# A change to a kernel

A Trainium2 kernel in raw Bass. Each change is traced through the code before it is run; then its result is given, and at the end why.

## The inputs

From the reference program:

~~~python
D_MODEL = 1024
BATCH = 1
SEQ = 256
DEPTH = 2
NORM_EPS = 1e-6
GLA_HEADS = 4
GLA_DV = D_MODEL // 8
GLA_DK = GLA_DV // 2
GLA_LOWRANK = 16
GLA_TAU = 16.0
GLA_CHUNK = 64
NSA_HEADS = 8
NSA_KV_GROUPS = 2
NSA_HEAD_DIM = D_MODEL // 16
CMP_BLOCK = 32
CMP_STRIDE = 16
CMP_HIDDEN = 4 * NSA_HEAD_DIM
SEL_BLOCK = 64
N_SELECT = 8
WINDOW = 512
Q_BLOCK = 128
D_INNER = 2 * D_MODEL
SSM_HEAD_DIM = 64
SSM_HEADS = D_INNER // SSM_HEAD_DIM
SSM_GROUPS = 4
SSM_STATE = 128
CONV_K = 4
SSM_CHUNK = 64
CONV_CH = D_INNER + 2 * SSM_GROUPS * SSM_STATE
FFN_DENSE = ((8 * D_MODEL // 3 + 127) // 128) * 128
N_EXPERTS = 8
TOP_K = 2
FFN_EXPERT = 7 * D_MODEL // 2
N_EVEN = (DEPTH + 1) // 2
N_ODD = DEPTH // 2
HYB_SPLITS = (GLA_HEADS * GLA_DK, GLA_HEADS * GLA_DK, GLA_HEADS * GLA_DV, GLA_LOWRANK, GLA_HEADS * GLA_DV,
              NSA_HEADS * NSA_HEAD_DIM, 6 * NSA_KV_GROUPS * NSA_HEAD_DIM, 3 * NSA_HEADS)
HYB_IN = sum(HYB_SPLITS)
SSM_SPLITS = (D_INNER, CONV_CH, SSM_HEADS)
def setup_inputs(seed=0):
    out = dict(first_inputs(seed))
    for name, value in second_inputs(seed + 1).items():
        if name != "x":
            out[name + "_2"] = value
    return out
def setup_inputs(seed=0):
    import zlib
    import numpy as np
    out = dict(_drawn_inputs(seed))
    spreads = {}
    factors = {'gla_gk_bias': 5.297,
     'nsa_cmp_pe': 4.675,
     'ssm_conv_b': 4.262,
     'ssm_d': 2.986,
     'pre_norm_gain_2': 2.835,
     'post_norm_gain_2': 3.711,
     'b_ada_2': 2.973}
    for name, (base, spread) in spreads.items():
        noise = np.random.default_rng([zlib.crc32(name.encode()), seed]).standard_normal(out[name].shape)
        drawn = base * np.exp(spread * noise) if base else spread * noise
        out[name] = __import__('jax').numpy.asarray(drawn.astype(out[name].dtype))
    for name, factor in factors.items():
        out[name] = (out[name] * factor).astype(out[name].dtype)
    return out
~~~

## The kernel

This version passes the check below. Parts that the changes do not touch are left out, as marked.

~~~python
import math
import numpy as np
import concourse.bass as bass
from concourse import mybir
from contextlib import ExitStack
F32 = mybir.dt.float32
F32R = mybir.dt.float32r
I32 = mybir.dt.int32
ALU = mybir.AluOpType
ACT = mybir.ActivationFunctionType
AX = mybir.AxisListType
D = 1024
T = 256
NT = 2
KD = 8
EPS = 1e-6
# ... lines 17 to 19 left out
HALF = 2048
# ... lines 21 to 37 left out
    at, out = 0, {}
# ... lines 39 to 46 left out
    at, out = 0, {}
# ... lines 48 to 53 left out
class Program:
# ... lines 55 to 76 left out
    def put(self, name, build, waits, signal=True):
        if signal:
            self.count[name] += 1
        self.queue[name].append((flat(waits), build, (self.sem[name], 1) if signal else None))
# ... lines 81 to 83 left out
    def dve(self, build, *waits):
        return self.put("vector", build, waits)
# ... lines 86 to 89 left out
    def dma(self, name, channel, out, in_, *waits):
        channel[1] += 16
        self.queue[name].append((flat(waits), lambda e: e.dma_start(out, in_), (channel[0], 16)))
# ... lines 93 to 95 left out
    def fence(self):
        marks = [(self.sem[n], self.count[n]) for n in self.NAMES[:4]]
        for n in self.NAMES[:4]:
            self.queue[n].append((flat(marks), None, None))
        return marks
# ... lines 101 to 133 left out
class Slots:
    def __init__(self, bufs):
        self.bufs, self.last, self.at = bufs, [[] for _ in bufs], 0
    def take(self):
        i = self.at % len(self.bufs)
        self.at += 1
        return i, self.bufs[i], self.last[i]
    def give(self, i, *tokens):
        self.last[i] = list(tokens)
class Ring:
    def __init__(self, P, slots, order):
        self.P, self.slots, self.order = P, slots, order
        self.asked, self.ready = [], {}
# ... lines 147 to 154 left out
        src, width = self.order[n]
        self.ready[n] = self.P.dma("sync", self.chan[i], self.slots[i][:, 0:width], src, after)
    def next(self, src, width=HALF):
        n = len(self.asked)
        self.asked.append((src, width))
        return n, self.slots[n % len(self.slots)], self.ready.get(n)
    def done(self, n, *tokens):
        self.load(n + len(self.slots), list(tokens))
class Split:
    def __init__(self, P, ring, high, low, order):
        self.P, self.ring, self.high, self.low, self.order = P, ring, high, low, order
        self.asked, self.ready, self.free = [], {}, [None] * len(high)
        self.made, self.raw, self.first = 0, None, []
    def make(self, src, width, part):
        P, i = self.P, self.made % len(self.high)
# ... lines 170 to 180 left out
        self.ready[self.made] = [a, b]
        self.made += 1
    def next(self, src, width, part):
        m = len(self.asked)
        self.asked.append((src, width, part))
        if self.order is None:
            self.make(src, width, part)
        elif m == 0:
            for k in range(len(self.high)):
                self.make(*self.order[k])
        i = m % len(self.high)
        return m, (self.high[i][:, 0:width // 2], self.low[i][:, 0:width // 2]), self.ready[m]
    def done(self, m, *tokens):
        self.free[m % len(self.high)] = list(tokens)
        if self.order is not None and m + len(self.high) < len(self.order):
            self.make(*self.order[m + len(self.high)])
class Reload:
    def __init__(self, P, slots):
        self.P, self.slots, self.n = P, slots, 0
        self.chan = [P.channel(f"s_r{i}") for i in range(len(slots))]
        self.free = [None for _ in slots]
    def next(self, src, width=HALF):
        i = self.n % len(self.slots)
        self.n += 1
        return i, self.slots[i], self.P.dma("sync", self.chan[i], self.slots[i][:, 0:width], src, self.free[i])
    def done(self, i, *tokens):
        self.free[i] = list(tokens)
# ... lines 208 to 215 left out
def build_model(nc, d, out, ctx):
    CL, CW = const_layout()
# ... lines 218 to 223 left out
    X = sb("X", [128, NT, D])
# ... lines 225 to 233 left out
    st = sb("st", [128, 64])
# ... lines 235 to 243 left out
    def schedule(pairs, order):
        P = Program(nc, ctx, sems)
        def C(name):
            a, w = CL[name]
            return cst[:, a:a + w]
        def V(name):
            a, w = PL[name]
            return par[:, a:a + w]
# ... lines 252 to 257 left out
            def get(self, *shape):
                n = int(np.prod(shape))
                assert self.at + n <= ARENA, (self.at, n)
                ap = arena[:, self.at:self.at + n]
                self.at += n
                if len(shape) == 2:
                    ap = ap.rearrange("p (a b) -> p a b", b=shape[1])
                elif len(shape) == 3:
                    ap = ap.rearrange("p (a b c) -> p a b c", b=shape[1], c=shape[2])
                return ap
        AR = Arena()
        head = P.dma("sync", P.channel("s_head"), par[:, :], d["par"])
        ring = Ring(P, ring_mem, order)
        split = Split(P, ring, split_hi, split_lo, pairs)
        first = P.channel("s_first")
        for dst, src in ((X[:, :, :], d["x"].rearrange("(t p) n -> p t n", p=128)), (cst[:, :], d["cst"]), (small[:, :], d["small"]),
                         (postok[:, :], d["pos"]), (d_dtw[:, :, :], d["dtw"])):
# ... lines 275 to 279 left out
        cmp2 = small[:, 0:256].rearrange("p (j h n) -> p j h n", j=2, h=2)
        gkup = small[0:16, 256:512]
        rows32 = small[:, 512:608].rearrange("p (a n) -> p a n", a=3)
        PB = Slots(banks)
# ... lines 284 to 292 left out
        def copy_on(which, out_, in_, *waits):
            if which == 0:
                return P.dve(lambda e: e.tensor_copy(out_, in_), *waits)
            return P.act(lambda e: e.activation(out_, in_, ACT.Copy), *waits)
        def tt(out_, a, b, op, *waits):
            return P.dve(lambda e: e.tensor_tensor(out_, a, b, op), *waits)
        def stt(out_, a, s, b, op0, op1, *waits):
            return P.dve(lambda e: e.scalar_tensor_tensor(out=out_, in0=a, scalar=s, in1=b, op0=op0, op1=op1), *waits)
        def ts(out_, a, s1, s2, op0, op1, *waits):
            if op1 is None:
                return P.dve(lambda e: e.tensor_scalar(out_, a, s1, None, op0), *waits)
            return P.dve(lambda e: e.tensor_scalar(out_, a, s1, s2, op0, op1), *waits)
        def recip(out_, a, *waits):
            return P.dve(lambda e: e.reciprocal(out_, a), *waits)
        def actf(out_, in_, f, *waits, bias=0.0, scale=1.0, accum=None):
            if accum is None:
                return P.act(lambda e: e.activation(out_, in_, f, bias=bias, scale=scale), *waits)
            return P.act(lambda e: e.activation(out_, in_, f, bias=bias, scale=scale, accum_out=accum), *waits)
        def mm(out_, a, b, start, stop, *waits, signal=False):
            return P.pe(lambda e: e.matmul(out_, a, b, start=start, stop=stop, skip_group_check=True),
                        *waits, signal=signal)
        def tr(out_, in_, n, *waits):
            return P.pe(lambda e: e.transpose(out_, in_, ident[0:n, 0:n]), *waits)
        def rsqrt(y, v, t0, *waits):
            a = actf(t0, v, ACT.Ln, *waits)
            a = actf(y, t0, ACT.Exp, a, scale=-0.5)
            b = tt(t0, y, v, ALU.mult, a)
            b = tt(t0, t0, y, ALU.mult, b)
            b = ts(t0, t0, -0.5, 1.5, ALU.mult, ALU.add, b)
            return tt(y, y, t0, ALU.mult, b)
# ... lines 323 to 373 left out
        def bg(n=2):
            for _ in range(n):
                if left:
                    left.pop(0)()
# ... lines 378 to 393 left out
        def row_bc(dst, cols, n, *waits):
            toks = []
            for c in range(0, n, 4):
                m = min(4, n - c)
                bi, bank, free = PB.take()
                for j in range(m):
                    tok = mm(bank[:, j * 128:(j + 1) * 128], cols[:, c + j:c + j + 1].broadcast_to([128, 128]), ident, True, True,
                             free, *waits, signal=(j == m - 1))
                toks.append(copy_on(1, dst[:, c * 128:(c + m) * 128], bank[:, 0:m * 128], tok))
                PB.give(bi, toks[-1])
            return toks
        def norm_mod(i):
# ... lines 406 to 408 left out
            toks = [actf(xn[:, t, :], X[:, t, :], ACT.Square, accum=ss[:, t:t + 1]) for t in range(NT)]
# ... lines 410 to 412 left out
            done = []
            for t in range(NT):
                x1 = ts(xn[:, t, :], X[:, t, :], y[:, t:t + 1], None, ALU.mult, None, b)
                for h in range(2):
# ... lines 417 to 421 left out
                    ends = []
                    for j in range(4):
                        k = 4 * h + j
                        o_, i_ = full[:, j, :], bank[:, j * 128:(j + 1) * 128]
# ... lines 426 to 432 left out
                    c1 = actf(hi, full, ACT.Copy, ends)
                    c2 = tt(lo, full, hi, ALU.subtract, c1)
# ... lines 435 to 441 left out
        def mm3(out_, a, b, start, stop, *waits, signal=False):
            mm(out_, a[0], b[0], start, False, *waits)
            mm(out_, a[0], b[1], False, False)
            return mm(out_, a[1], b[0], False, stop, signal=signal)
        def item(src, n, outs, *waits):
            for quarter in range(4):
                half, part = quarter // 2, quarter % 2
                if part == 0:
                    bg(1)
                m, w, ready = split.next(src[:, half * 4 * n:(half + 1) * 4 * n], 4 * n, part)
                wv = [x_.rearrange("p (k n) -> p k n", k=2) for x_ in w]
                for o_, t, c, width, first in outs:
                    for kk in range(2):
                        k = 2 * quarter + kk
                        wp = [x_[:, kk, c:c + width] for x_ in wv]
                        if t is None:
                            hp = [x_[:, k, :] for x_ in (hH, hL)]
                            tok = mm3(o_, wp, hp, k == 0 and first, k == 7, ready, *waits, signal=(kk == 1))
                        else:
                            hp = [x_[:, k, t * 128:(t + 1) * 128] for x_ in (hH, hL)]
                            tok = mm3(o_, hp, wp, k == 0 and first, k == 7, ready, *waits, signal=(kk == 1))
                split.done(m, tok)
            return tok
        def silu_(dst, src, tmp, *waits):
            return actf(dst, src, ACT.Silu, *waits)
        def turn(src, dst, n, *waits, scale=None):
            ends = []
            for k in range(0, n, 2):
                bi, bank, free = PB.take()
                for j in range(2):
                    for t in range(NT):
                        p = tr(bank[:, j * 256 + t * 128:j * 256 + (t + 1) * 128],
                               src[:, t, (k + j) * 128:(k + j + 1) * 128], 128, free, *waits)
                i_ = bank[:, :].rearrange("p (a b) -> p a b", a=2)
                if isinstance(dst, tuple):
                    hi, lo = (v_[:, k:k + 2, :] for v_ in dst)
                    t1 = actf(hi, i_, ACT.Copy, p)
# ... lines 479 to 487 left out
        def out_proj(pieces, tiles, src, *waits):
            H = Hold(4)
            for k in range(tiles):
                it, part = k // 2, k % 2
                half = src[it // 2, :, HALF * (it % 2):HALF * (it % 2) + HALF]
                m, w, ready = split.next(half, HALF, part)
                for t in range(NT):
                    for c in range(2):
                        tok = mm3(H.bufs[2 * t + c][:, :], [v_[:, k % 8, t * 128:(t + 1) * 128] for v_ in pieces[k // 8]],
                                  [x_[:, c * 512:(c + 1) * 512] for x_ in w], k == 0, k == tiles - 1, ready,
                                  H.last[2 * t + c], *waits, signal=(t == 1 and c == 1))
# ... lines 499 to 510 left out
        def attend(branches, pairs, finish):
            pbuf = Slots([AR.get(2, 256) for _ in range(4)])
            tbuf = Slots([AR.get(512) for _ in range(3)])
            mbuf = Slots([AR.get(2) for _ in range(4)])
# ... lines 515 to 517 left out
            H = Hold(2)
            def scores(i):
                bg(1)
# ... lines 521 to 524 left out
                pi, p, pfree = pbuf.take()
                mi, mx, mfree = mbuf.take()
                for j in range(2):
                    h = pairs[g][j]
                    tok = mm(bank[:, j * 256:j * 256 + nk], qT(h)[:, t * 128:(t + 1) * 128], kT(h)[:, 0:nk], True, True,
                             free, signal=(j == 1))
                ends = []
                for j in range(2):
                    h = pairs[g][j]
                    ends.append(stt(p[:, j, 0:nk], table[:, t * 256:t * 256 + nk], slope(h), bank[:, j * 256:j * 256 + nk],
                                    ALU.mult, ALU.add, tok, pfree))
                PB.give(bi, *ends)
                r = P.dve(lambda e: e.tensor_reduce(mx, p[:, :, 0:nk], AX.X, ALU.max, negate=True), ends, mfree)
                sums = sbuf[2 * b + t]
                es = [actf(p[:, j, 0:nk], p[:, j, 0:nk], ACT.Exp, r, bias=mx[:, j:j + 1], accum=sums[:, pairs[g][j]:pairs[g][j] + 1])
                      for j in range(2)]
                mbuf.give(mi, *es)
                stt_[i] = (pi, p, es)
            def turns(i):
                b, t, g = work[i]
                pi, p, es = stt_[i]
# ... lines 546 to 548 left out
                for j in range(2):
                    for s in range(t + 1):
                        tok = tr(bank[:, n * 128:(n + 1) * 128], p[:, j, s * 128:(s + 1) * 128], 128, es, free)
                        n += 1
                pbuf.give(pi, tok)
                cp = copy_on(i % 2, pT[:, 0:n * 128], bank[:, 0:n * 128], tok, tfree)
                PB.give(bi, cp)
                stt_[i] = (ti, pT, cp, es)
            def values(i):
                b, t, g = work[i]
                ti, pT, cp, es = stt_.pop(i)
                v = branches[b][2]
                ob = H.bufs[t]
                n = 0
                for j in range(2):
                    for s in range(t + 1):
                        h = pairs[g][j]
                        tok = mm(ob[:, h * 64:(h + 1) * 64], pT[:, n * 128:(n + 1) * 128], v(h, s), s == 0, s == t,
                                 cp, H.last[t], signal=True)
                        n += 1
                tbuf.give(ti, tok)
                if g == 3:
                    H.last[t] = finish(b, t, ob, sbuf[2 * b + t], [tok] + es)
            pipeline(len(work), (scores, turns, values), 2)
            H.back()
        def hybrid():
            norm_mod(0)
            start_phase()
            qa = AR.get(2, T)
            ka = AR.get(2, T)
            va = AR.get(NT, 512)
            ra = AR.get(NT, 512)
            qb = AR.get(4, T)
            kc2 = AR.get(2, T)
            vc2 = AR.get(2, T)
            kslc = AR.get(T)
            kwin = AR.get(T)
            vs = AR.get(NT, 256)
            lrT = AR.get(T)
            gb = AR.get(NT, 24)
            mix = AR.get(NT, D)
            off = [0]
            def hyb_item(m, outs, *waits):
                at = off[0]
                off[0] += 8 * m
                return item(d["hyb_w_in"][:, at:at + 8 * m], m, outs, *waits)
            def feat4():
                got = [PB.take() for _ in range(4)]
                p = hyb_item(512, [(g_[1][:, 0:256], None, 128 * j, 128, True) for j, g_ in enumerate(got)], [g_[2] for g_ in got])
                return got, p
            got, p = feat4()
            for j, (bi, bank, _) in enumerate(got):
                PB.give(bi, copy_on(j % 2, (qa if j < 2 else ka)[:, j % 2, :], bank[:, 0:256], p))
            for dst in (va, ra):
                got = [PB.take() for _ in range(NT)]
                p = hyb_item(512, [(g_[1][:, :], t, 0, 512, True) for t, g_ in enumerate(got)], [g_[2] for g_ in got])
                for t, (bi, bank, _) in enumerate(got):
                    PB.give(bi, copy_on(t, dst[:, t, :], bank[:, :], p))
            got, p = feat4()
            for j, (bi, bank, _) in enumerate(got):
                PB.give(bi, ts(qb[:, j, :], bank[:, 0:256], 0.125, None, ALU.mult, None, p))
            got, p = feat4()
            for j, (bi, bank, _) in enumerate(got):
                if j < 2:
                    dst = kc2 if j == 0 else vc2
                    ends = []
                    for g in range(2):
                        ends.append(copy_on(j, dst[0:64, g, :], bank[64 * g:64 * g + 64, 0:256], p))
                        ends.append(copy_on(j, dst[64:128, g, 0:255], bank[64 * g:64 * g + 64, 1:256], p))
                    PB.give(bi, *ends)
                else:
                    PB.give(bi, copy_on(j % 2, (kslc if j == 2 else kwin)[:, :], bank[:, 0:256], p))
            lr = AR.get(NT, 16)
            got = [PB.take() for _ in range(NT)]
            p = hyb_item(296, [(g_[1][:, 0:296], t, 0, 296, True) for t, g_ in enumerate(got)], [g_[2] for g_ in got])
            for t, (bi, bank, _) in enumerate(got):
                e1 = copy_on(1, vs[:, t, :], bank[:, 0:256], p)
                e2 = copy_on(1, lr[:, t, :], bank[:, 256:272], p)
                a = actf(gb[:, t, :], bank[:, 272:296], ACT.Exp, p, scale=-1.0)
                PB.give(bi, e1, e2, a)
                a = ts(gb[:, t, :], gb[:, t, :], 1.0, None, ALU.add, None, a)
                recip(gb[:, t, :], gb[:, t, :], a)
                bi, bank, free = PB.take()
                q = tr(bank[0:16, 0:128], lr[:, t, :], 128, e2, free)
# ... lines 633 to 833 stand in the diff
            br = []
            for kt, vo in ((kslc, 0), (kwin, 128)):
                br.append((lambda h: qb[hp_(h), h % 4, :], lambda h, kt=kt: kt[hp_(h), :],
                           lambda h, s, vo=vo: vs[:, s, vo + 64 * (h // 4):vo + 64 * (h // 4) + 64],
                           C("dist"), lambda h: slopes[h]))
            tmpo = [AR.get(8, 64) for _ in range(2)]
            otok = [None, None]
            def finish(b, t, bank, sums, toks):
                r = recip(sums, sums, toks)
                r = tt(sums, sums, gb[:, t, 1 + b:24:3], ALU.mult, r)
                a = tt(tmpo[t], bank[:, :].rearrange("p (h n) -> p h n", h=8), sums.unsqueeze(2).broadcast_to([128, 8, 64]),
                       ALU.mult, r, otok[t])
                otok[t] = tt(ob[t], ob[t], tmpo[t], ALU.add, a, ob_tok[t])
                ob_tok[t] = otok[t]
                return [a]
            attend(br, ((0, 1), (2, 3), (4, 5), (6, 7)), finish)
            P.fence()
            e = turn(mix, rT, 8)
            AR.at = 0
            H, tok = out_proj((rT,), 8, d["hyb_w_out"], e)
            P.fence()
            add_gated(0, H, tok, AR.get(4, 512))
        def ffn(gu, down_, tiles, after_h, load=None, hx=None):
            us = units(tiles)
            H = Hold(4)
            if load is None:
                aslots = Slots([[v_[:, i * 1024:(i + 1) * 1024].rearrange("p (k n) -> p k n", k=4) for v_ in (rH, rL)]
                                for i in range(2)])
            else:
                aslots = Slots([AR.get(4, T) for i in range(2)])
            sslots = Slots([AR.get(2, T) for i in range(2)])
            state = {}
            def evac(bi, bank, p, ab, j, afree):
                si, sl, sfree = sslots.take()
                a = actf(sl[:, 0, :], bank[:, 0:256], ACT.Silu, p, sfree)
                if load is not None:
                    m = [tt(ab[:, j, :], sl[:, 0, :], bank[:, 256:512], ALU.mult, a, afree)]
                    PB.give(bi, *m)
                else:
                    m = tt(sl[:, 1, :], sl[:, 0, :], bank[:, 256:512], ALU.mult, a)
                    PB.give(bi, m)
                    c1 = actf(ab[0][:, j, :], sl[:, 1, :], ACT.Copy, m, afree)
                    m = [c1, tt(ab[1][:, j, :], sl[:, 1, :], ab[0][:, j, :], ALU.subtract, c1, afree)]
                sslots.give(si, *m)
                return m
            def up(u):
                f, nt = us[u]
                ai, ab, afree = aslots.take()
                ends = []
                for it in range(nt // 2):
                    src = gu[f // 2 + it, :, :]
                    got = [PB.take() for _ in range(2)]
                    outs = [(g_[1][:, 256 * r:256 * r + 256], None, 256 * r + 128 * q, 128, r == 0)
                            for q, g_ in enumerate(got) for r in range(2)]
                    free = [g_[2] for g_ in got]
                    if load is None:
                        p = item(src, 512, outs, free, after_h)
                    else:
                        for half in range(2):
                            n, w, ready = load.next(src[:, half * HALF:(half + 1) * HALF])
                            wv = w.rearrange("p (k n) -> p k n", k=4)
                            for o_, _, c, width, first in outs:
                                for kk in range(4):
                                    k = 4 * half + kk
                                    p = mm(o_, wv[:, kk, c:c + width], hx[:, k, :], k == 0 and first, k == 7, ready, free,
                                           signal=(kk == 3))
                            load.done(n, p)
                    for q, (bi, bank, _) in enumerate(got):
                        ends += evac(bi, bank, p, ab, 2 * it + q, afree)
                state[u] = (ai, ab, ends)
            def down(u):
                f, nt = us[u]
                ai, ab, ends = state.pop(u)
                for kk in range(nt):
                    it, part = kk // 2, kk % 2
                    src = down_[u * 128:(u + 1) * 128, it * HALF:(it + 1) * HALF]
                    if load is None:
                        if part == 0:
                            bg(1)
                        n, w, ready = split.next(src, HALF, part)
                    elif part == 0:
                        n, raw, ready = load.next(src)
                    if load is not None:
                        w = [raw[:, part * QUARTER:(part + 1) * QUARTER]]
                    for t in range(NT):
                        for c in range(2):
                            o_, cs_, ts_ = H.bufs[2 * t + c][:, :], slice(c * 512, (c + 1) * 512), slice(t * 128, (t + 1) * 128)
                            first, last_ = f + kk == 0, f + kk == tiles - 1
                            sig = t == 1 and c == 1
                            if load is None:
                                tok = mm3(o_, [v_[:, kk, ts_] for v_ in ab], [x_[:, cs_] for x_ in w], first, last_,
                                          ready, ends, H.last[2 * t + c], signal=sig)
                            else:
                                tok = mm(o_, ab[:, kk, ts_], w[0][:, cs_], first, last_, ready, ends,
                                         H.last[2 * t + c], signal=sig)
                    if load is None:
                        split.done(n, tok)
                    elif part == 1:
                        load.done(n, tok)
                aslots.give(ai, tok)
# ... lines 934 to 945 left out
        def moe():
            start_phase()
            xn_at = AR.at
# ... lines 949 to 962 left out
            prev = []
            gates = []
            for t in range(NT):
# ... lines 966 to 986 left out
                prev = [x2]
# ... lines 988 to 1017 left out
            def gather(e_):
# ... lines 1019 to 1024 left out
                ends = []
                for q in range(2):
# ... lines 1027 to 1033 left out
                    es = [actf(full[:, j, :], bank[:, j * CAP:(j + 1) * CAP], ACT.Identity, p, ffree,
                               bias=mods[:, 3, 4 * q + j:4 * q + j + 1], scale=mods[:, 3, 8 + 4 * q + j:9 + 4 * q + j])
                          for j in range(4)]
                    PB.give(bi, *es)
                    c1 = actf(hg[0][:, 4 * q:4 * q + 4, :], full, ACT.Copy, es, hfree)
                    c2 = tt(hg[1][:, 4 * q:4 * q + 4, :], full, hg[0][:, 4 * q:4 * q + 4, :], ALU.subtract, c1, hfree)
# ... lines 1040 to 1050 left out
            H = Hold(2)
            NI = EXPERT_TILES // 2
            def up(q):
# ... lines 1054 to 1056 left out
                for quarter in range(4):
                    half, part = quarter // 2, quarter % 2
                    m, w, ready = split.next(d["moe_gu"][q, :, half * HALF:(half + 1) * HALF], HALF, part)
                    wv = [x_.rearrange("p (k n) -> p k n", k=2) for x_ in w]
                    for kk in range(2):
                        k = 2 * quarter + kk
                        p = mm3(bank[:, :], [v_[:, k, :] for v_ in hg], [x_[:, kk, :] for x_ in wv], k == 0, k == 7,
                                ready, free, hend, signal=(kk == 1))
# ... lines 1065 to 1500 left out
        def dump(i, src=None):
# ... lines 1502 to 1533 left out
def constants():
    CL, CW = const_layout()
    c = np.zeros((128, CW), np.float32)
    def put(name, a):
        at, w = CL[name]
# ... lines 1539 to 1610 left out
    q, k, v, lr, r, qb, kv, gb = np.split(w, [256, 512, 1024, 1040, 1552, 2064, 2832], axis=1)
    qb = qb.reshape(D, 2, 4, 64).transpose(0, 2, 1, 3).reshape(D, 512)
# ... lines 1613 to 1644 left out
~~~

## The check

Each version is built for the chip and then run in the instruction-level simulator with its race detector on. The run must end, and the outputs must be finite and agree with the reference within bounds. A version can fail by a data race, a semaphore race, a deadlock, NaN or inf, wrong values, a read of memory that it has not written, or a refusal by the build. The simulator fills memory that was never written with NaN and refuses most reads of bytes that still belong to an earlier tile.

## Change 1, to the kernel above

~~~diff
--- before.py
+++ after.py
@@ -633,201 +633,234 @@
                 PB.give(bi, copy_on(0, lrT[0:16, t * 128:(t + 1) * 128], bank[0:16, 0:128], q))
             P.fence()
             mark = AR.at
-            la = AR.get(2, T)
-            z = AR.get(2, T)
-            eb = AR.get(2, T)
-            ke = AR.get(2, T)
-            kem = AR.get(NT, 256)
-            attb = Slots([AR.get(128) for _ in range(4)])
-            S = AR.get(2, 128)
-            og = mix[:, :, 0:512]
-            gn = AR.get(128)
-            ldn = row_bc(gn, V("glan"), 1)
-            ends = []
-            dec = []
-            for j in range(2):
+            def gla():
+                la = AR.get(2, T)
+                z = AR.get(2, T)
+                eb = AR.get(2, T)
+                ke = AR.get(2, T)
+                kem = AR.get(NT, 256)
+                att = AR.get(4, 256)
+                og = mix[:, :, 0:512]
+                gn = AR.get(128)
+                ldn = row_bc(gn, V("glan"), 1)
+                zf, lf = (v_.rearrange("p j n -> p (j n)") for v_ in (z, la))
                 bi, bank, free = PB.take()
-                p = mm(bank[:, 0:256], gkup[:, j * 128:(j + 1) * 128], lrT[0:16, :], True, True, free, signal=True)
-                zz, ll = z[:, j, :], la[:, j, :]
-                t1 = ts(zz, bank[:, 0:256], V("gkb")[:, j:j + 1], None, ALU.add, None, p)
-                PB.give(bi, t1)
-                t2 = ts(ll, zz, -1.0, None, ALU.mult, None, t1)
-                t2 = tt(ll, zz, ll, ALU.max, t2)
-                t2 = actf(ll, ll, ACT.Exp, t2, scale=-1.0)
-                t2 = actf(ll, ll, ACT.Ln, t2, bias=1.0)
-                t2 = stt(ll, zz, 0.0, ll, ALU.min, ALU.subtract, t2)
-                t2 = ts(ll, ll, 1.0 / 16.0, None, ALU.mult, None, t2)
-                t2 = P.dve(lambda e, zz=zz, ll=ll: e.tensor_tensor_scan(zz, C("scanm"), ll, 0.0, ALU.mult, ALU.add), t2)
-                e1 = actf(eb[:, j, :], zz, ACT.Exp, t2)
+                for j in range(2):
+                    p = mm(bank[:, j * 256:(j + 1) * 256], gkup[:, j * 128:(j + 1) * 128], lrT[0:16, :], True, True, free, signal=True)
+                t1 = [ts(z[:, j, :], bank[:, j * 256:(j + 1) * 256], V("gkb")[:, j:j + 1], None, ALU.add, None, p) for j in range(2)]
+                PB.give(bi, *t1)
+                yield
+                t2 = ts(lf, zf, -1.0, None, ALU.mult, None, t1)
+                t2 = tt(lf, zf, lf, ALU.max, t2)
+                t2 = actf(lf, lf, ACT.Exp, t2, scale=-1.0)
+                t2 = actf(lf, lf, ACT.Ln, t2, bias=1.0)
+                yield
+                t2 = stt(lf, zf, 0.0, lf, ALU.min, ALU.subtract, t2)
+                t2 = ts(lf, lf, 1.0 / 16.0, None, ALU.mult, None, t2)
+                t2 = [P.dve(lambda e, j=j: e.tensor_tensor_scan(z[:, j, :], C("scanm"), la[:, j, :], 0.0, ALU.mult, ALU.add), t2)
+                      for j in range(2)]
+                yield
                 e2 = []
                 for n_ in range(4):
                     s = slice(64 * n_, 64 * n_ + 64)
-                    e2.append(actf(ke[:, j, s], zz[:, s], ACT.Exp, t2, bias=zz[:, 64 * n_ + 63:64 * n_ + 64], scale=-1.0))
-                t3 = tt(ke[:, j, :], ke[:, j, :], ka[:, j, :], ALU.mult, e2)
-                t5 = stt(qa[:, j, :], qa[:, j, :], 0.125, eb[:, j, :], ALU.mult, ALU.mult, e1)
-                e3 = actf(ll, zz, ACT.Exp, t2, scale=-1.0)
-                t4 = tt(ka[:, j, :], ka[:, j, :], ll, ALU.mult, e3, t3)
-                dec += [t3, t4, t5]
-            for t in range(NT):
-                bi, bank, free = PB.take()
-                for j in range(2):
-                    p = tr(bank[:, j * 128:(j + 1) * 128], ke[:, j, t * 128:(t + 1) * 128], 128, dec, free)
-                tok = copy_on(t, kem[:, t, :], bank[:, 0:256], p)
-                PB.give(bi, tok)
-                ends.append(tok)
-            Sc = [S] + [AR.get(2, 128) for _ in range(2)]
-            st_tok = None
-            for n_ in range(3):
-                bi, bank, free = PB.take()
-                t, half = n_ // 2, n_ % 2
-                r = slice(64 * half, 64 * half + 64)
-                for h in range(4):
-                    p = mm(bank[64 * (h % 2):64 * (h % 2) + 64, (h // 2) * 128:(h // 2) * 128 + 128],
-                           kem[r, t, h * 64:(h + 1) * 64], va[r, t, h * 128:(h + 1) * 128], True, True, ends, free, signal=(h == 3))
-                bsrc = bank[:, 0:256].rearrange("p (a b) -> p a b", a=2)
-                if n_ == 0:
-                    st_tok = copy_on(0, Sc[0][:, :, :], bsrc, p)
-                else:
-                    toks = []
+                    e2.append([actf(ke[:, j, s], z[:, j, s], ACT.Exp, t2, bias=z[:, j, 64 * n_ + 63:64 * n_ + 64], scale=-1.0)
+                               for j in range(2)])
+                e1 = actf(eb, z, ACT.Exp, t2)
+                e3 = actf(lf, zf, ACT.Exp, t2, scale=-1.0)
+                yield
+                t3 = tt(ke, ke, ka, ALU.mult, e2)
+                t5 = stt(qa, qa, 0.125, eb, ALU.mult, ALU.mult, e1)
+                t4 = tt(ka, ka, la, ALU.mult, e3, t3)
+                yield
+                ends = []
+                for t in range(NT):
+                    bi, bank, free = PB.take()
                     for j in range(2):
+                        p = tr(bank[:, j * 128:(j + 1) * 128], ke[:, j, t * 128:(t + 1) * 128], 128, t3, free)
+                    tok = copy_on(1, kem[:, t, :], bank[:, 0:256], p)
+                    PB.give(bi, tok)
+                    ends.append(tok)
+                yield
+                at_tok = {}
+                for t in range(NT):
+                    for odd in range(2):
+                        hp = slice(64 * odd, 64 * odd + 64)
+                        bi, bank, free = PB.take()
+                        for q in range(2):
+                            p = mm(bank[:, q * 128:(q + 1) * 128], ka[hp, q, t * 128:(t + 1) * 128], qa[hp, q, t * 128:(t + 1) * 128],
+                                   True, True, t4, t5, free, signal=(q == 1))
+                        ab = att[:, 2 * t + odd, :]
+                        a = ts(ab, bank[:, 0:256], 3e38, -3e38, ALU.min, ALU.max, p)
+                        PB.give(bi, a)
+                        ab = ab.rearrange("p (q n) -> p q n", q=2)
+                        at_tok[t, odd] = tt(ab, ab, C("glam").unsqueeze(1).broadcast_to([128, 2, 128]), ALU.mult, a)
+                    yield
+                Sc = [AR.get(2, 128) for _ in range(3)]
+                got = []
+                for n_ in range(3):
+                    bi, bank, free = PB.take()
+                    t, half = n_ // 2, n_ % 2
+                    r = slice(64 * half, 64 * half + 64)
+                    for h in range(4):
+                        p = mm(bank[64 * (h % 2):64 * (h % 2) + 64, (h // 2) * 128:(h // 2) * 128 + 128],
+                               kem[r, t, h * 64:(h + 1) * 64], va[r, t, h * 128:(h + 1) * 128], True, True, ends, free, signal=(h == 3))
+                    got.append((bi, bank, p))
+                st_tok = []
+                for n_, (bi, bank, p) in enumerate(got):
+                    bsrc = bank[:, 0:256].rearrange("p (a b) -> p a b", a=2)
+                    if n_ == 0:
+                        toks = [copy_on(0, Sc[0][:, :, :], bsrc, p)]
+                    else:
                         c = 64 * n_ + 63
-                        toks.append(stt(Sc[n_][:, j, :], Sc[n_ - 1][:, j, :], eb[:, j, c:c + 1], bsrc[:, j, :],
-                                        ALU.mult, ALU.add, p, st_tok))
-                    st_tok = toks
-                PB.give(bi, st_tok)
-            last = []
-            for t in range(NT):
-                bi, bank, free = PB.take()
-                for h in range(4):
-                    hp = slice(64 * (h % 2), 64 * (h % 2) + 64)
-                    b2, bk2, free2 = PB.take()
-                    p = mm(bk2[:, 0:128], ka[hp, h // 2, t * 128:(t + 1) * 128], qa[hp, h // 2, t * 128:(t + 1) * 128],
-                           True, True, dec, free2, signal=True)
-                    ai, ab, afree = attb.take()
-                    a = ts(ab, bk2[:, 0:128], 3e38, -3e38, ALU.min, ALU.max, p, afree)
-                    PB.give(b2, a)
-                    a = tt(ab, ab, C("glam"), ALU.mult, a)
-                    o_ = bank[:, h * 128:(h + 1) * 128]
-                    p = mm(o_, ab, va[:, t, h * 128:(h + 1) * 128], True, False, a, free, signal=True)
-                    attb.give(ai, p)
-                    for half in range(2):
-                        n_ = 2 * t + half
-                        if n_ == 0:
-                            continue
-                        p = mm(bank[64 * half:64 * half + 64, h * 128:(h + 1) * 128],
-                               qa[hp, h // 2, n_ * 64:n_ * 64 + 64], Sc[n_ - 1][hp, h // 2, :], False, half == 1,
-                               st_tok, signal=True)
-                c1 = copy_on(t, og[:, t, :], bank[:, :], p)
-                PB.give(bi, c1)
-                last.append(c1)
-            v8, y8, t8 = st[:, 32:40], st[:, 40:48], st[:, 48:56]
-            sq = AR.get(128)
-            prev = None
-            for t in range(NT):
-                for h in range(4):
-                    prev = actf(sq, og[:, t, h * 128:(h + 1) * 128], ACT.Square, last, prev, accum=v8[:, 4 * t + h:4 * t + h + 1])
-            b = ts(v8, v8, 1.0 / 128, EPS, ALU.mult, ALU.add, prev)
-            b = rsqrt(y8, v8, t8, b)
-            for t in range(NT):
-                m = mix[:, t, 0:512]
-                rr = silu_(ra[:, t, :], ra[:, t, :], None)
-                c = None
-                for h in range(4):
-                    c = stt(og[:, t, h * 128:(h + 1) * 128], og[:, t, h * 128:(h + 1) * 128], y8[:, 4 * t + h:4 * t + h + 1], gn,
-                            ALU.mult, ALU.mult, b, ldn)
-                tt(m, og[:, t, :], ra[:, t, :], ALU.mult, rr, c)
-            P.fence()
-            AR.at = mark
-            hid = AR.get(2, 2, 30)
-            htm = AR.get(2, 2, 30)
-            biasc = AR.get(2, 2)
-            kcT = AR.get(15)
-            vcm = AR.get(2, 64)
-            pe_ = V("pe").rearrange("p (j m) -> p j m", j=2)
-            hid_tok = []
-            for j in range(2):
-                src = kc2 if j == 0 else vc2
-                two = [ring.next(d["cmp_w1"][j, :, HALF * q:HALF * q + HALF]) for q in range(2)]
-                ready = [x_[2] for x_ in two]
-                wv = [x_[1][:, :].rearrange("p (m n) -> p m n", m=8) for x_ in two]
-                bi, bank, free = PB.take()
-                for hh in range(2):
-                    for m in range(16):
-                        rhs = src[:, :, 2 * m:2 * m + 16 * 14 + 1:16]
-                        mm(bank[:, hh * 32:hh * 32 + 30], wv[m // 8][:, m % 8, hh * 128:(hh + 1) * 128], rhs, m == 0, m == 15, ready, free)
-                    for m in range(16):
-                        p = mm(bank[:, 64 + hh:65 + hh], wv[m // 8][:, m % 8, hh * 128:(hh + 1) * 128], pe_[:, j, m:m + 1], m == 0, m == 15,
-                               ready, signal=(m == 15))
-                for x_ in two:
-                    ring.done(x_[0], p)
-                bt = copy_on(0, biasc[:, j, :], bank[:, 64:66], p)
-                for hh in range(2):
-                    a, q = hid[:, j, hh, :], htm[:, j, hh, :]
-                    t1 = ts(a, bank[:, hh * 32:hh * 32 + 30], biasc[:, j, hh:hh + 1], None, ALU.add, None, bt)
-                    t2 = tt(q, a, a, ALU.mult, t1)
-                    t2 = ts(q, q, 0.044715, 1.0, ALU.mult, ALU.add, t2)
-                    t2 = tt(q, q, a, ALU.mult, t2)
-                    t2 = actf(q, q, ACT.Exp, t2, scale=-2.0 * math.sqrt(2.0 / math.pi))
-                    t2 = ts(q, q, 1.0, None, ALU.add, None, t2)
-                    t2 = recip(q, q, t2)
-                    t2 = tt(a, a, q, ALU.mult, t2)
-                    hid_tok.append(t2)
-                PB.give(bi, t1)
-            bi, bank, free = PB.take()
-            for g in range(2):
-                for hh in range(2):
-                    p = mm(bank[64 * g:64 * g + 64, 0:15], cmp2[:, 0, hh, :], hid[:, 0, hh, 15 * g:15 * g + 15], hh == 0, hh == 1,
-                           hid_tok, free, signal=True)
-            c1 = copy_on(0, kcT, bank[:, 0:15], p)
-            PB.give(bi, c1)
-            bi, bank, free = PB.take()
-            for g in range(2):
-                for hh in range(2):
-                    p = mm(bank[0:15, 64 * g:64 * g + 64], hid[:, 1, hh, 15 * g:15 * g + 15], cmp2[:, 1, hh, :], hh == 0, hh == 1,
-                           hid_tok, free, signal=True)
-            c2 = copy_on(0, vcm[0:15, :, :], bank[0:15, 0:128].rearrange("p (a b) -> p a b", a=2), p)
-            PB.give(bi, c2)
+                        toks = [stt(Sc[n_][:, j, :], Sc[n_ - 1][:, j, :], eb[:, j, c:c + 1], bsrc[:, j, :],
+                                    ALU.mult, ALU.add, p, toks) for j in range(2)]
+                    st_tok.append(toks)
+                    PB.give(bi, *toks)
+                yield
+                last = []
+                for t in range(NT):
+                    bi, bank, free = PB.take()
+                    for h in range(4):
+                        hp = slice(64 * (h % 2), 64 * (h % 2) + 64)
+                        p = mm(bank[:, h * 128:(h + 1) * 128], att[:, 2 * t + h % 2, (h // 2) * 128:(h // 2 + 1) * 128],
+                               va[:, t, h * 128:(h + 1) * 128], True, False, at_tok[t, h % 2], free, signal=True)
+                        for half in range(2):
+                            n_ = 2 * t + half
+                            if n_ == 0:
+                                continue
+                            p = mm(bank[64 * half:64 * half + 64, h * 128:(h + 1) * 128],
+                                   qa[hp, h // 2, n_ * 64:n_ * 64 + 64], Sc[n_ - 1][hp, h // 2, :], False, half == 1,
+                                   st_tok[n_ - 1], signal=True)
+                    c1 = copy_on(0, og[:, t, :], bank[:, :], p)
+                    PB.give(bi, c1)
+                    last.append(c1)
+                    yield
+                v8, y8, t8 = st[:, 32:40], st[:, 40:48], st[:, 48:56]
+                sq = [AR.get(128) for _ in range(2)]
+                prev = []
+                for t in range(NT):
+                    for h in range(4):
+                        prev.append(actf(sq[h % 2], og[:, t, h * 128:(h + 1) * 128], ACT.Square, last, prev[-2:-1],
+                                         accum=v8[:, 4 * t + h:4 * t + h + 1]))
+                b = ts(v8, v8, 1.0 / 128, EPS, ALU.mult, ALU.add, prev)
+                b = rsqrt(y8, v8, t8, b)
+                rr = silu_(ra, ra, None)
+                yield
+                for t in range(NT):
+                    c = [stt(og[:, t, h * 128:(h + 1) * 128], og[:, t, h * 128:(h + 1) * 128], y8[:, 4 * t + h:4 * t + h + 1], gn,
+                             ALU.mult, ALU.mult, b, ldn) for h in range(4)]
+                    tt(mix[:, t, 0:512], og[:, t, :], ra[:, t, :], ALU.mult, rr, c)
             ob = [mix[:, t, 512:1024].rearrange("p (h n) -> p h n", h=8) for t in range(NT)]
             ob_tok = [None, None]
-            fac = AR.get(8)
-            pc = AR.get(8, 15)
-            pcT = AR.get(8, 128)
-            prev = None
-            for t in range(NT):
-                cb_ = C("cmpb")[:, t * 120:(t + 1) * 120].rearrange("p (h n) -> p h n", h=8)
-                cm_ = C("cmpm")[:, t * 120:(t + 1) * 120].rearrange("p (h n) -> p h n", h=8)
+            def windows(src, g, q):
+                rows = src[:, g, 16 * q:16 * q + 240]
+                return rows.rearrange("p (n m two) -> p m n two", m=8, two=2)[:, :, :, 0]
+            def compressed():
+                win = AR.get(16, 30)
+                hid = AR.get(4, 30)
+                htm = AR.get(4, 30)
+                kcT = AR.get(15)
+                vcm = AR.get(2, 64)
+                fac = AR.get(NT, 8)
+                pc = AR.get(NT, 8, 15)
+                pcT = [v_.rearrange("p g (a n) -> p (g a) n", n=128) for v_ in (kc2, vc2)] + [AR.get(4, 128) for _ in range(2)]
+                pe_ = V("pe").rearrange("p (j m) -> p j m", j=2)
+                wf = None
+                b0, bank, free = PB.take()
+                for j in range(2):
+                    src = kc2 if j == 0 else vc2
+                    wt = [tt(win[:, 8 * q:8 * q + 8, 15 * g:15 * g + 15], windows(src, g, q),
+                             pe_[:, j, 8 * q:8 * q + 8].unsqueeze(2).broadcast_to([128, 8, 15]), ALU.add, wf)
+                          for g in range(2) for q in range(2)]
+                    two = [ring.next(d["cmp_w1"][j, :, HALF * q:HALF * q + HALF]) for q in range(2)]
+                    ready = [x_[2] for x_ in two]
+                    wv = [x_[1][:, :].rearrange("p (m n) -> p m n", m=8) for x_ in two]
+                    for hh in range(2):
+                        c = (2 * j + hh) * 32
+                        for m in range(16):
+                            p = mm(bank[:, c:c + 30], wv[m // 8][:, m % 8, hh * 128:(hh + 1) * 128], win[:, m, :], m == 0, m == 15,
+                                   ready, wt, free, signal=(m == 15))
+                    wf = p
+                    for x_ in two:
+                        ring.done(x_[0], p)
+                    yield
+                t1 = copy_on(0, hid, bank[:, 0:128].rearrange("p (a n) -> p a n", a=4)[:, :, 0:30], p)
+                PB.give(b0, t1)
+                t2 = tt(htm, hid, hid, ALU.mult, t1)
+                t2 = ts(htm, htm, 0.044715, 1.0, ALU.mult, ALU.add, t2)
+                t2 = tt(htm, htm, hid, ALU.mult, t2)
+                t2 = actf(htm, htm, ACT.Exp, t2, scale=-2.0 * math.sqrt(2.0 / math.pi))
+                yield
+                t2 = ts(htm, htm, 1.0, None, ALU.add, None, t2)
+                t2 = recip(htm, htm, t2)
+                hid_tok = tt(hid, hid, htm, ALU.mult, t2)
+                bi, bank, free = PB.take()
+                for g in range(2):
+                    for hh in range(2):
+                        p = mm(bank[64 * g:64 * g + 64, 0:15], cmp2[:, 0, hh, :], hid[:, hh, 15 * g:15 * g + 15], hh == 0, hh == 1,
+                               hid_tok, free, signal=True)
+                c1 = copy_on(0, kcT, bank[:, 0:15], p)
+                PB.give(bi, c1)
+                bi, bank, free = PB.take()
+                for g in range(2):
+                    for hh in range(2):
+                        p = mm(bank[0:15, 64 * g:64 * g + 64], hid[:, 2 + hh, 15 * g:15 * g + 15], cmp2[:, 1, hh, :], hh == 0, hh == 1,
+                               hid_tok, free, signal=True)
+                c2 = copy_on(0, vcm[0:15, :, :], bank[0:15, 0:128].rearrange("p (a b) -> p a b", a=2), p)
+                PB.give(bi, c2)
+                yield
+                cb_, cm_ = (C(n_).rearrange("p (t h n) -> p t h n", t=2, h=8) for n_ in ("cmpb", "cmpm"))
                 a = []
                 for g in range(2):
                     hp = slice(64 * g, 64 * g + 64)
                     bi, bank, free = PB.take()
-                    for h in range(4):
-                        p = mm(bank[:, h * 16:h * 16 + 15], qb[hp, h, t * 128:(t + 1) * 128], kcT[hp, :], True, True, c1, free,
-                               signal=(h == 3))
-                    bv = bank[:, 0:64].rearrange("p (h n) -> p h n", h=4)[:, :, 0:15]
-                    a.append(tt(pc[:, 4 * g:4 * g + 4, :], bv, cb_[:, 4 * g:4 * g + 4, :], ALU.add, p, prev))
-                    PB.give(bi, a[-1])
-                r = P.dve(lambda e: e.tensor_reduce(fac, pc, AX.X, ALU.max), a, prev)
-                a = tt(pc, pc, fac.unsqueeze(2).broadcast_to([128, 8, 15]), ALU.subtract, r)
-                a = actf(pc, pc, ACT.Exp, a)
-                a = tt(pc, pc, cm_, ALU.mult, a)
-                r = P.dve(lambda e: e.tensor_reduce(fac, pc, AX.X, ALU.add), a)
-                r = ts(fac, fac, 1e-20, None, ALU.max, None, r)
-                r = recip(fac, fac, r)
-                r = tt(fac, fac, gb[:, t, 0:24:3], ALU.mult, r)
+                    for t in range(NT):
+                        for h in range(4):
+                            c = 64 * t + 16 * h
+                            p = mm(bank[:, c:c + 15], qb[hp, h, t * 128:(t + 1) * 128], kcT[hp, :], True, True, c1, free,
+                                   signal=(t == 1 and h == 3))
+                    bv = bank[:, 0:128].rearrange("p (t h n) -> p t h n", t=2, h=4)
+                    ends = [tt(pc[:, t, 4 * g:4 * g + 4, :], bv[:, t, :, 0:15], cb_[:, t, 4 * g:4 * g + 4, :], ALU.add, p)
+                            for t in range(NT)]
+                    a += ends
+                    PB.give(bi, *ends)
+                pv, mv = (v_.rearrange("p t h n -> p (t h) n") for v_ in (pc, cm_))
+                fv = fac.rearrange("p t h -> p (t h)")
+                r = P.dve(lambda e: e.tensor_reduce(fv, pv, AX.X, ALU.max), a)
+                a = tt(pv, pv, fv.unsqueeze(2).broadcast_to([128, 16, 15]), ALU.subtract, r)
+                a = actf(pv, pv, ACT.Exp, a)
+                yield
+                a = tt(pv, pv, mv, ALU.mult, a)
+                r = P.dve(lambda e: e.tensor_reduce(fv, pv, AX.X, ALU.add), a)
+                r = ts(fv, fv, 1e-20, None, ALU.max, None, r)
+                r = recip(fv, fv, r)
+                r = tt(fac, fac, gb[:, :, 0:24:3], ALU.mult, r)
                 cps = []
-                for hh in range(2):
+                for i in range(4):
                     b2, bk2, free2 = PB.take()
                     for j in range(4):
-                        p = tr(bk2[0:15, j * 128:(j + 1) * 128], pc[:, 4 * hh + j, :], 128, a, free2)
-                    cp = copy_on(hh, pcT[0:15, 4 * hh:4 * hh + 4, :], bk2[0:15, :].rearrange("p (a b) -> p a b", a=4), p, prev)
+                        p = tr(bk2[0:15, j * 128:(j + 1) * 128], pv[:, 4 * i + j, :], 128, a, free2)
+                    cp = copy_on(i % 2, pcT[i][0:15, :, :], bk2[0:15, :].rearrange("p (a b) -> p a b", a=4), p)
                     PB.give(b2, cp)
                     cps.append(cp)
-                bi, bank, free = PB.take()
-                for h in range(8):
-                    p = mm(bank[:, h * 64:(h + 1) * 64], pcT[0:15, h, :], vcm[0:15, h // 4, :], True, True, cps, c2, free, signal=True)
-                prev = tt(ob[t], bank[:, :].rearrange("p (h n) -> p h n", h=8), fac.unsqueeze(2).broadcast_to([128, 8, 64]), ALU.mult, p, r)
-                PB.give(bi, prev)
-                ob_tok[t] = prev
+                yield
+                for t in range(NT):
+                    bi, bank, free = PB.take()
+                    for h in range(8):
+                        p = mm(bank[:, h * 64:(h + 1) * 64], pcT[2 * t + h // 4][0:15, h % 4, :], vcm[0:15, h // 4, :], True, True, cps, c2, free,
+                               signal=True)
+                    ob_tok[t] = tt(ob[t], bank[:, :].rearrange("p (h n) -> p h n", h=8), fac[:, t, :].unsqueeze(2).broadcast_to([128, 8, 64]),
+                                   ALU.mult, p, r)
+                    PB.give(bi, ob_tok[t])
+                    yield
+            tracks = [gla(), compressed()]
+            while tracks:
+                for track in list(tracks):
+                    bg(1)
+                    if next(track, track) is track:
+                        tracks.remove(track)
+            P.fence()
+            AR.at = mark
             slopes = [2.0 ** (-(h + 1)) for h in range(8)]
             def hp_(h):
                 return slice(64 * (h // 4), 64 * (h // 4) + 64)
~~~

### Trace

1. The diff is one hunk with four parts.
- GLA becomes the generator `gla()`: both `j` share one bank, `attb` slots become `att` (4×256), three state banks are taken before any give, `sq` is doubled, waits are narrowed (`t3`, `t4`, `t5`, `st_tok[n_ - 1]`).
- The `P.fence()` and `AR.at = mark` between GLA and the compressed branch are removed.
- The compressed branch becomes `compressed()`: new `windows()` and `win`, the bias matmuls are removed, `b0` is taken once for both `j`, `pc` and `fac` gain a `t` axis, `pcT[0]`, `pcT[1]` alias `kc2`, `vc2`.
- A round-robin driver calls `bg(1)` before each `next`; the fence and `AR.at = mark` follow it.

2. Interleave order. Each round runs `bg(1)`, a GLA segment, `bg(1)`, a compressed segment.
- R1: GLA takes one bank in `row_bc` (n=1) and one for the gate; compressed takes `b0`, runs j=0, yields.
- R2: GLA runs `t2` up to Ln, no bank; compressed runs j=1, yields.
- R3: GLA scans, no bank; compressed copies to `hid` and calls `PB.give(b0, t1)`.
- All other takes are given inside their own segment.

3. Can `b0` be handed out again while held? `Slots.take` is a plain rotation, `i = self.at % len(self.bufs)`. Between the take in R1 and the give in R3 the printed code takes no bank; only four `bg(1)` calls intervene. The three state banks are taken and given with no yield between, and `feat4` already holds four from the same pool. The bodies queued in `left` and the list `banks` are left out.

4. Does `windows` read inside what was written? `rows = src[:, g, 16 * q:16 * q + 240]` is split as n=15, m=8, two=2, element 0: column = 16q + 16n + 2m, n ≤ 14, m ≤ 7.
- q=0: columns 0..238. q=1: columns 16..254; the slice ends at 256.
- The writer is `copy_on(j, dst[64:128, g, 0:255], ...)`, so column 255 of the upper partitions is unwritten; the view takes even columns only, the last being 254.
- With M = 8q+m the old view gave 2M + 16n = 16q + 2m + 16n, the same column.

5. Values of the folded bias. Old: W·x + W·pe. New: `win = windows + pe_[:, j, 8q:8q+8]`, then W·win, equal by linearity. Columns of `win[:, m, :]` run (g, n), as the old `rhs` did. `hid` index a = 2j+hh matches `c = (2 * j + hh) * 32` = 0, 32, 64, 96 and the readers `hid[:, hh]` and `hid[:, 2 + hh]`. The copy reads `[:, :, 0:30]`, exactly the written columns.

6. Reuse of `win`. For j=1 the four `wt` writes wait on `wf`, the last matmul of j=0, signalled at `m == 15`. Matmuls complete in program order, so `wf` covers all 32 readers. Each matmul waits `ready, wt, free`. `ring.done(x_[0], p)` uses the same last `p`.

7. PSUM groups. The Trainium skill, PSUM, states that a first matmul clears the written-bits of its bank × quadrants, not the data. In `b0` the four groups run in sequence, each closed before the next starts, and finished columns keep their data. In the output bank, head h starts on 128 partitions, its half-partition matmuls accumulate, then h+1 starts. In every shared bank (gate, `att`, `pc`, `b0`) the single reading engine waits on the last matmul, so no PE write overlaps a read.

8. Row tiles. `ka[hp, ...]` matmuls use one bank per `odd`, and `kcT[hp, :]` one per `g`. In the output bank, K=64 matmuls of rows 0–63 (h even) and 64–127 (h odd) are separated by a full 128-row matmul, in unchanged order. The old per-head score matmul and its DVE wait between heads are gone; full-array and 64-row matmuls are different tiling modes, and the Trainium skill, PSUM, reports the collision for row tiles of one mode. This stays a residual risk.

9. GLA waits.
- `ts(lf, zf, ...)` waits both `t1`. The scans overwrite `z` after the `t2` chain, which includes the last reader `stt`.
- `e3` writes `la` after both scans that read it. `t4` waits `e3, t3`, ordering its write of `ka` after `t3` read it.
- Transposes read `ke` after `t3`. Score matmuls wait `t4, t5`.
- Later `qa` readers follow those on PE. `eb[:, j, c:c + 1]` is read after `p`, a matmul behind the `t5` wait, and `t5` waited `e1`.
- For n_=1 the comprehension's `toks` is the n_=0 copy, since the name is rebound only afterwards; n_=2 sees n_=1. `st_tok[n_ - 1]` pairs with `Sc[n_ - 1]` for n_ = 1, 2, 3.
- `att[:, 2t + h%2, (h//2)*128:...]` holds head 2q+odd = h.

10. `sq`. `prev[-2:-1]` is empty for indices 0 and 1, which write `sq[0]` and `sq[1]`; index k ≥ 2 waits k−2, the previous writer of the same buffer. The writes to `og` wait `b`, which descends from all of `prev`; the final `tt` waits all four `c` and `rr`.

11. Alias `pcT[0..1]`. The copy into `kc2[0:15]` waits `p` ← `a` ← score matmuls ← `c1` ← `hid_tok` ← `t1` ← last `b0` matmul, behind waits on both sets of `wt`, the only readers of `kc2` and `vc2`. Shape (2,256) becomes (4,128). Row `4i + j` of `pv` is t = i//2, h = 4(i%2)+j, which matches `pcT[2t + h//4][:, h%4]`.

12. Softmax chain. `fv` add-reduce waits `a`, descending from the subtract that read `fv`. `cmpb`/`cmpm` are 240 wide = 2×8×15. `gb[:, :, 0:24:3]` is (2,8), like `fac`.

13. Removed fence. The tracks now own disjoint arena ranges and disjoint halves of `mix`; shared inputs were written before the earlier fence. Cross-track waits are all on tokens already issued, so no cycle forms. The new final fence precedes `attend`'s reuse of the arena.

14. Arena. GLA: 4×512 + 512 + 1024 + 128 + 768 + 256 = 4736 floats, against 4096 before. Compressed: 480+240+15+128+16+240+1024 = 2143. The peak above `mark` is 6879, against `attend`'s 2048+1536+8+1024 = 4616 at least. Growth is about 2260 floats. `ARENA` is left out, so the total cannot be formed.

15. Weighing. No printed line leaves an unordered access, an unwritten read or a changed value. The open points are the arena assert, `bg` during the hold of `b0`, and step 8. The riskiest new access is the overwrite of `kc2`/`vc2` through `pcT`, closed by the chain through `hid_tok` back to the matmuls waiting on `wt`. The forecast is a pass.

Verdict before the run: it passes the check (chance of passing: 72 in 100).

### Result

The version failed with a data race.

~~~text
PsumBankConflict: PSUM bank conflict (core 0): PE WRITE(ps3) and the earlier PE WRITE(ps3) both use PSUM bank 3, partitions 64-95, and nothing orders them: the earlier instruction is PE instruction #663 and engine PE is only synchronized with PE instructions through #653. PSUM collision: two Tensor Engine matmuls from different row tiles (stationary operands at SBUF partitions 0 and 64, tiling mode 64x64) write the same PSUM bank quadrant (partitions 64-127 and 64-127) without ordering. The PE array runs different row tiles of one tiling mode concurrently; on trn2 this is NRT error 1004 (PSUM_COLLISION) at 4 or more fp32 columns per matmul and silently wrong sums at 1-2 columns.
Prior Instruction I-798 :  PE Matmult wait:S[s_vector]>=175 out=[dt.float32@ps3_set+32768:[[512, 64], [1, 128]]] in=[dt.float32@arena_set+14383:[[16100, 64], [1, 128]], dt.float32@arena_set+64:[[16100, 64], [1, 64]]] start_tensor_calc=False stop_tensor_calc=True tile_size=(64, 64) tile_position=(0, 64)  update:S[s_tensor]++1
Current Instruction I-800 :  PE Matmult out=[dt.float32@ps3_set+32896:[[512, 64], [1, 128]]] in=[dt.float32@arena_set+1044783:[[16100, 64], [1, 128]], dt.float32@arena_set+1030464:[[16100, 64], [1, 64]]] start_tensor_calc=False stop_tensor_calc=True tile_size=(64, 64) tile_position=(64, 64)  update:S[s_tensor]++1
~~~

## Trying a fix

Step 8 found this: I-798 is head 0 on rows 0–63, I-800 head 1 on rows 64–127, both `half` 1 of `t` 0 in ps3. The race detector does not count the full matmul between them as ordering them. Each head needs a wait on the previous head's last token; the other printed row-tile banks keep one row half.

~~~diff
--- before.py
+++ after.py
@@ -724,5 +724,5 @@
                         hp = slice(64 * (h % 2), 64 * (h % 2) + 64)
                         p = mm(bank[:, h * 128:(h + 1) * 128], att[:, 2 * t + h % 2, (h // 2) * 128:(h // 2 + 1) * 128],
-                               va[:, t, h * 128:(h + 1) * 128], True, False, at_tok[t, h % 2], free, signal=True)
+                               va[:, t, h * 128:(h + 1) * 128], True, False, at_tok[t, h % 2], free, p, signal=True)
                         for half in range(2):
                             n_ = 2 * t + half
~~~

Each head's full matmul now waits for the completion of the preceding head's last row-tile matmul, so the next row half starts only after it. For the first head, `p` is the last state matmul, already issued, so no cycle forms. No space is added. The whole compressed track was issued before this point; only the GLA tail and the unchanged code after it could hide a second fault, so a pass is likely. Chance of passing: 88 in 100.

The patched version passed the check.

The run confirms the added wait: each head's full matmul follows the previous head's last row-tile matmul, and nothing later fails (the patched version was not run on a chip). That cures the fault. "Each head needs" is too strong: separate banks would also serve. So is "only the GLA tail and the unchanged code after it could hide a second fault": the failing run reports no comparison of outputs, so wrong values from the compressed track could still have been hidden. "For the first head, `p` is the last state matmul" holds for t=0 alone; at t=1 it is head 3 of t=0, an unneeded wait across banks.

## Why change 1 failed

The message and the Trainium skill, PSUM, agree on the rule: different row tiles of one tiling mode must not write one bank × quadrant without software synchronization. Before the change, `mm(o_, ab, ..., a, free)` waited on DVE work behind a score matmul issued after the previous head's state matmul.

On a chip (not run) an overlap at 128 columns means error 1004; whether the full-array matmul between prevents it was not tested.

The trace in hindsight. Step 8 reached the place but argued that the pair is "separated by a full 128-row matmul" and that "full-array and 64-row matmuls are different tiling modes". The argument from modes compares each state matmul only with its full-array neighbour; the next head's state matmul has the same 64x64 mode. The printed waits give no order: `at_tok[t, h % 2]`, `free` and `st_tok[n_ - 1]` were all created before the head loop, so none follows head 0's state matmul.

Step 15 is false in "No printed line leaves an unordered access", and it ranked the `pcT` alias above this pair. The arena counts 4736, 2143 and 6879 hold. Step 14's "Growth is about 2260 floats" does not: the old code had no `AR.at = mark` between the compressed branch and `attend`, so its peak above `mark` was at least 1539 + 4616 = 6155 floats, and the growth is at most 724. The arena growth and the hold of `b0` across `bg(1)` stand unchanged in the patched version, which passed.

To carry over. When a change moves or removes work that stood between matmuls and ordered them, list every pair of matmuls of one tiling mode that write one PSUM bank × quadrant from different operand start partitions, adjacent or not. Each pair needs a PE wait that descends from the earlier matmul's completion or an explicit PE drain between the two, or outputs in separate banks or quadrants, or stationary operands that start on the same partition, or different tiling modes.
